# A change to a kernel

A Trainium2 kernel in Tile. Each change is traced through the code before it is run; then its result is given, and at the end why.

## The inputs

From the reference program:

~~~python
D_MODEL = 1024
BATCH = 1
SEQ = 128
DEPTH = 1
DEC_BATCH = 1
DEC_SEQ = 1024
PAST_LEN = 128
GRID_W = 64
N_HEADS_A = 8
HEAD_K = 128
HEAD_V = 128
D_A = N_HEADS_A * HEAD_V
N_GROUPS_B = 4
GROUP_B = 128
D_B = N_GROUPS_B * GROUP_B
CHUNK = 32
EPS = 1e-6
SPLITS = (D_A, 2 * D_A, 3 * D_A, 4 * D_A, 5 * D_A, 5 * D_A + D_B, 5 * D_A + 2 * D_B,
          5 * D_A + 2 * D_B + D_MODEL)
D_IN = 5 * D_A + 2 * D_B + 2 * D_MODEL
kernel_name = "hgrn2_fnet_gated_diffusion_step"
_drawn_inputs = setup_inputs
def setup_inputs(seed: int = 0) -> dict:
    key = jax.random.key(seed)
    ks = jax.random.split(key, 16)
    D = D_MODEL
    f32 = jnp.float32
    return {
        "x_prompt": jax.random.normal(ks[0], (BATCH, SEQ, D), f32),
        "x_sample": jax.random.normal(ks[1], (DEC_BATCH, DEC_SEQ, D), f32),
        "state_hgrn": 0.3 * jax.random.normal(ks[2], (DEC_BATCH, DEPTH, 2, N_HEADS_A, HEAD_K, HEAD_V), f32),
        "c": jax.random.normal(ks[3], (DEC_BATCH, D), f32),
        "c_ctx": jax.random.normal(ks[4], (D,), f32),
        "norm_w": 1.0 + 0.01 * jax.random.normal(ks[5], (DEPTH, D), f32),
        "w_ada": 0.5 * D ** -0.5 * jax.random.normal(ks[6], (DEPTH, D, 3 * D), f32),
        "b_ada": 0.02 * jax.random.normal(ks[7], (DEPTH, 3 * D), f32),
        "w_in": D ** -0.5 * jax.random.normal(ks[8], (DEPTH, D, D_IN), f32),
        "lb_raw": 0.5 * jax.random.normal(ks[9], (DEPTH, 2, D_A), f32),
        "gnorm_w": 1.0 + 0.01 * jax.random.normal(ks[10], (DEPTH, D_A), f32),
        "w_pa": D_A ** -0.5 * jax.random.normal(ks[11], (DEPTH, D_A, D), f32),
        "w_pb": D_B ** -0.5 * jax.random.normal(ks[12], (DEPTH, D_B, D), f32),
        "w_o": D ** -0.5 * jax.random.normal(ks[13], (DEPTH, D, D), f32),
        "final_norm_w": 1.0 + 0.01 * jax.random.normal(ks[14], (D,), f32),
    }
def setup_inputs(seed=0):
    import zlib
    import numpy as np
    out = dict(_drawn_inputs(seed))
    spreads = {}
    factors = {'state_hgrn': 200.0, 'norm_w': 16.872, 'gnorm_w': 200.0, 'final_norm_w': 179.858}
    for name, (base, spread) in spreads.items():
        noise = np.random.default_rng([zlib.crc32(name.encode()), seed]).standard_normal(out[name].shape)
        drawn = base * np.exp(spread * noise) if base else spread * noise
        out[name] = __import__('jax').numpy.asarray(drawn.astype(out[name].dtype))
    for name, factor in factors.items():
        out[name] = (out[name] * factor).astype(out[name].dtype)
    return out
~~~

## The kernel

This version passes the check below. Lines that stand in the diff are not repeated here, as marked.

~~~python
from contextlib import ExitStack
import numpy as np
import concourse.bass as bass
import concourse.tile as tile
from concourse import mybir
from concourse._compat import with_exitstack
from concourse.masks import make_identity
F32 = mybir.dt.float32
F32R = mybir.dt.float32r
I32 = mybir.dt.int32
AF = mybir.ActivationFunctionType
ALU = mybir.AluOpType
PSUM = bass.MemoryType.PSUM
P = 128
D = 1024
KT = D // P
LC = 128
LS = 1024
T = LC + LS
NCH = T // P
TW = 384
NT = T // TW
NH = 8
NG = 4
DEPTH = 1
GRID_W = 64
ROWS = LS // GRID_W
EPS = 1e-6
LEVELS = (1, 2, 4, 8, 16)
def view(ap, off, dims):
    return bass.AP(ap.tensor, ap.offset + off, [list(ap.ap[0])] + [list(d) for d in dims])
@with_exitstack
# ... lines 33 to 52 stand in the diff
    nc.vector.memset(ones, 1.0)
    eps = const.tile([P, 1], F32, name="eps")
    nc.vector.memset(eps, EPS)
    cv = const.tile([P, KT, 2], F32, name="cv")
    nc.sync.dma_start(cv, cvec)
    small = const.tile([P, KT * 2 * 3], F32, name="small")
    nc.sync.dma_start(small[:, 0:16], b_ada_c)
    nc.sync.dma_start(small[:, 16:24], norm_w)
    nc.sync.dma_start(small[:, 24:32], gnorm)
    nc.sync.dma_start(small[:, 32:48], lb_raw)
    b_col, nw_col, gn_col, lb_in = small[:, 0:16], small[:, 16:24], small[:, 24:32], small[:, 32:48]
    m_i = const.tile([P, len(LEVELS), 32], I32, name="m_i")
    nc.sync.dma_start(m_i, masks_i)
    m_d = const.tile([P, 32], F32, name="m_d")
    nc.sync.dma_start(m_d, mask_d)
    lb = const.tile([P, 16], F32, name="lb")
    omlb = const.tile([P, 16], F32, name="omlb")
    lbw = const.tile([P, 4, 16], F32, name="lbw")
    mx, ex, sm, cs = (lbw[:, i, :] for i in range(4))
    nc.vector.tensor_copy(mx, lb_in)
    nc.vector.tensor_tensor(out=ex, in0=lb_in, in1=mx, op=ALU.subtract)
    nc.scalar.activation(ex, ex, AF.Exp)
    nc.vector.reciprocal(sm, ex)
    nc.vector.tensor_tensor(out=cs, in0=ex, in1=sm, op=ALU.mult)
    nc.vector.tensor_tensor(out=lb, in0=cs, in1=cs, op=ALU.subtract)
    nc.vector.tensor_scalar(out=omlb, in0=lb, scalar1=-1.0, scalar2=1.0, op0=ALU.mult, op1=ALU.add)
# ... lines 79 to 97 stand in the diff
        for i, (sh, sl, mh, ml) in enumerate(pairs):
            nc.tensor.matmul(out, lhsT=sh, rhs=mh, start=i == 0, stop=False)
# ... lines 100 to 106 stand in the diff
            mm3(ps, [(hi[:, k, :], lo[:, k, :], h_hi[k][:, ts], h_lo[k][:, ts]) for k in range(KT)])
            evac(t, ts, ps)
    B_Q, B_FF, B_FB, B_ZA, B_U, B_ZB, B_GA, B_GB = 0, 8, 16, 24, 32, 36, 40, 48
    def silu_mul(pool, ps, out, gain=None):
        sg = pool.tile([P, TW], F32, tag="sg", name="sg", bufs=2)
        nc.scalar.activation(sg, ps, AF.Sigmoid)
        if gain is None:
# ... lines 114 to 125 stand in the diff
            lat = xs[k][:, LC:].rearrange("p (r c) -> p r c", c=GRID_W)
            if k < 4:
# ... lines 128 to 159 stand in the diff
            for g, ts in ((0, slice(0, LC)), (1, slice(LC, T))):
                nc.vector.scalar_tensor_tensor(out=xs[k][:, ts], in0=xs[k][:, ts], scalar=ab[:, g:g + 1],
                                               in1=rstd[:, ts], op0=ALU.mult, op1=ALU.mult)
# ... lines 163 to 171 stand in the diff
                mm3(ps, [(h_hi[k][:, cs_], h_lo[k][:, cs_], hi[:, k, :], lo[:, k, :]) for k in range(KT)])
                vo = vp.tile([P, 256], F32, tag="vo", name="vo")
# ... lines 174 to 180 stand in the diff
        nc.sync.dma_start(xd, ctx_dft)
        sd = fc.tile([P, 4, 2, 257], F32, name="sd")
        nc.sync.dma_start(sd, seq_dft)
        sr = fc.tile([1, 257], F32, name="sr")
        nc.sync.dma_start(sr, sign_row)
        for g in range(NG):
            u = fp.tile([P, T], F32, name="u")
            def ev_u(t, ts, ps):
                nc.vector.tensor_copy(u[:, ts], ps)
            project(B_U + g, ev_u)
            zs = fp.tile([P, T], F32, name="zs")
            def ev_z(t, ts, ps):
                silu_mul(fp, ps, zs[:, ts])
            project(B_ZB + g, ev_z)
            yf = fp.tile([P, T], F32, name="yf")
            vc = scan_ps()
            nc.tensor.matmul(vc[:, :2 * P], lhsT=u[:, :LC], rhs=cd, start=True, stop=True)
            vcs = fp.tile([P, 2, P], F32, name="vcs")
            nc.scalar.copy(vcs, vc[:, :2 * P])
            yc = scan_ps()
            for i in range(2):
                nc.tensor.matmul(yc[:, :P], lhsT=vcs[:, i, :], rhs=xd[:, i, :], start=i == 0, stop=i == 1)
            nc.vector.tensor_tensor(out=yf[:, :LC], in0=yc[:, :P], in1=zs[:, :LC], op=ALU.mult)
            pm = fp.tile([P, 2, 513], F32, name="pm")
            ul = u[:, LC:]
            nc.vector.tensor_tensor(out=pm[:, 0, 1:512], in0=ul[:, 1:512], in1=view(u, LC + 1023, [[-1, 511]]), op=ALU.add)
            nc.vector.tensor_tensor(out=pm[:, 1, 1:512], in0=ul[:, 1:512], in1=view(u, LC + 1023, [[-1, 511]]), op=ALU.subtract)
            nc.vector.tensor_copy(pm[:, 0, 0:513:512], ul[:, 0:513:512])
            fo = fp.tile([P, 4, 256], F32, name="fo")
            nc.vector.tensor_tensor(out=fo[:, 0, :], in0=pm[:, 0, 0:256], in1=view(pm, 512, [[-1, 256]]), op=ALU.add)
            nc.vector.tensor_tensor(out=fo[:, 1, :], in0=pm[:, 0, 0:256], in1=view(pm, 512, [[-1, 256]]), op=ALU.subtract)
            nc.vector.tensor_tensor(out=fo[:, 2, 1:256], in0=pm[:, 1, 1:256], in1=view(pm, 513 + 511, [[-1, 255]]), op=ALU.subtract)
            nc.vector.tensor_tensor(out=fo[:, 3, 1:256], in0=pm[:, 1, 1:256], in1=view(pm, 513 + 511, [[-1, 255]]), op=ALU.add)
            nc.vector.memset(fo[:, 2, 0:1], 0.0)
            nc.vector.tensor_copy(fo[:, 3, 0:1], pm[:, 1, 256:257])
            vf = fp.tile([P, 4, 2, P], F32, name="vf")
            for f in range(4):
                ps = scan_ps()
                for i in range(2):
                    nc.tensor.matmul(ps[:, i * P:(i + 1) * P], lhsT=fo[:, f, i * P:(i + 1) * P], rhs=cd[:, f // 2, :],
                                     start=True, stop=True)
                nc.scalar.copy(vf[:, f], ps[:, :2 * P])
            ps = scan_ps()
            nc.tensor.matmul(ps[0:1, :P], lhsT=pm[:, 0, 256:257], rhs=cd[:, 0, :], start=True, stop=True)
            v256 = fp.tile([1, P], F32, name="v256")
            nc.scalar.copy(v256, ps[0:1, :P])
            for odd in range(2):
                n = 256 if odd else 257
                pe, po = scan_ps(), scan_ps()
                for i in range(2):
                    nc.tensor.matmul(pe[:, :n], lhsT=vf[:, odd, i, :], rhs=sd[:, odd, i, :n], start=i == 0,
                                     stop=i == 1 and odd == 1)
                if not odd:
                    nc.tensor.matmul(pe[:, :n], lhsT=v256, rhs=sr, start=False, stop=True)
                for i in range(2):
                    nc.tensor.matmul(po[:, :n], lhsT=vf[:, 2 + odd, i, :], rhs=sd[:, 2 + odd, i, :n], start=i == 0, stop=i == 1)
                os_ = fp.tile([P, 257], F32, name="os_")
                nc.scalar.copy(os_[:, :n], po[:, :n])
                r0 = 0 if odd else 1
                nu = 256 if odd else 255
                nc.vector.tensor_tensor(out=view(yf, LC + odd, [[2, n]]), in0=pe[:, :n], in1=os_[:, :n], op=ALU.subtract)
                nc.vector.tensor_tensor(out=view(yf, LC + 1024 - 2 * r0 - odd, [[-2, nu]]), in0=pe[:, r0:r0 + nu],
# ... lines 243 to 261 stand in the diff
        S = s1.tile([P, 2, KT, P], F32, name="S")
        nc.sync.dma_start(S[:, 0, 0, :], state[0, hd])
        nc.sync.dma_start(S[:, 1, KT - 1, :], state[1, hd])
        for d in range(2):
            def ev_f(t, ts, ps):
                nc.scalar.activation(ff[:, d, ts], ps, AF.Sigmoid)
            project((B_FB if d else B_FF) + hd, ev_f)
            i = d * 8 + hd
            nc.vector.tensor_scalar(out=ff[:, d, :], in0=ff[:, d, :], scalar1=omlb[:, i:i + 1], scalar2=lb[:, i:i + 1],
                                    op0=ALU.mult, op1=ALU.add)
            nc.vector.tensor_scalar(out=kk[:, d, :], in0=ff[:, d, :], scalar1=-1.0, scalar2=1.0, op0=ALU.mult, op1=ALU.add)
        def ev_q(t, ts, ps):
            silu_mul(s2, ps, q[:, ts])
        project(B_Q + hd, ev_q)
# ... lines 276 to 281 stand in the diff
        nc.vector.tensor_tensor(out=k0, in0=kk[:, 0, :], in1=kk[:, 1, :], op=ALU.add)
        a32 = s1.tile([P, NCH, 32], F32, name="a32")
        att = s1.tile([P, NCH, P], F32, name="att")
        kk2 = kk.rearrange("p d t -> p (d t)")
        qq2 = qq.rearrange("p d t -> p (d t)")
        ff2 = ff.rearrange("p d t -> p (d t)")
        def grow(m):
            dims = [[2 * m, T // (2 * m)], [T + m, 2], [1, m]]
            for x, off, step in ((qq2, T + m, -(T + m)), (kk2, m, T - m)):
                xv = view(x, 0, dims)
                nc.vector.tensor_tensor(out=xv, in0=xv, in1=view(ff2, off, [[2 * m, T // (2 * m)], [step, 2], [0, m]]),
                                        op=ALU.mult)
            fv = [view(ff2, o, [[T, 2], [2 * m, T // (2 * m)]]) for o in (0, m)]
            nc.vector.tensor_tensor(out=fv[0], in0=fv[0], in1=fv[1], op=ALU.mult)
        for m in (0,) + LEVELS:
            ps = scan_ps()
            if m:
                km = s2.tile([P, T], F32, name="km")
                dims = [[2 * m, T // (2 * m)], [T + m, 2], [1, m]]
                nc.scalar.copy(km.rearrange("p (b i m) -> p b i m", i=2, m=m), view(kk2, 0, dims))
            for c in range(NCH):
                for j in range(4):
                    t0 = c * P + 32 * j
                    if m == 0:
                        lhsT, rhs = k0[:, t0:t0 + 32], q[:, t0:t0 + 32]
                    else:
                        dims = [[2 * m, 16 // m], [T + m, 2], [1, m]]
                        lhsT, rhs = km[:, t0:t0 + 32], view(qq2, t0, dims)
                    nc.tensor.matmul(ps[32 * j:32 * j + 32, c * 32:c * 32 + 32], lhsT=lhsT, rhs=rhs, start=True, stop=True)
            pv = ps[:, :NCH * 32].rearrange("p (c t) -> p c t", t=32)
            if m == 0:
                nc.vector.tensor_tensor(out=a32, in0=pv, in1=m_d.unsqueeze(1).broadcast_to([P, NCH, 32]), op=ALU.mult)
            else:
                nc.vector.copy_predicated(out=a32, mask=m_i[:, LEVELS.index(m), :].unsqueeze(1).broadcast_to([P, NCH, 32]),
                                          data=pv)
                grow(m)
        ps = scan_ps()
        for c in range(NCH):
            for j in range(4):
                t0, t1 = c * P + 32 * j, c * P + 32 * (j ^ 1)
                nc.tensor.matmul(ps[32 * j:32 * j + 32, c * 32:c * 32 + 32], lhsT=kk[:, j % 2, t0:t0 + 32],
                                 rhs=qq[:, 1 - j % 2, t1:t1 + 32], start=True, stop=True)
        for j in range(4):
            r = slice(32 * j, 32 * j + 32)
            nc.scalar.copy(att[r, :, r], a32[r])
            o = 32 * (j ^ 1)
            nc.scalar.copy(att[r, :, o:o + 32], ps[r, :NCH * 32].rearrange("p (c t) -> p c t", t=32))
        grow(32)
        for c0, c1 in ((0, 5), (5, 9)):
            ps = scan_ps()
            for c in range(c0, c1):
                for j in range(2):
                    t0, t1 = c * P + 64 * j, c * P + 64 * (1 - j)
                    nc.tensor.matmul(ps[64 * j:64 * j + 64, (c - c0) * 64:(c - c0) * 64 + 64], lhsT=kk[:, j, t0:t0 + 64],
                                     rhs=qq[:, 1 - j, t1:t1 + 64], start=True, stop=True)
            for j in range(2):
                r = slice(64 * j, 64 * j + 64)
                nc.scalar.copy(att[r, c0:c1, 64 * (1 - j):64 * (1 - j) + 64],
                               ps[r, :(c1 - c0) * 64].rearrange("p (c t) -> p c t", t=64))
        grow(64)
        ns = s1.tile([P, 2, P], F32, name="ns")
        jobs = [(0, 0), (1, 0)]
        for j in range(KT - 1):
            jobs += [(0, 1 + j), (1, KT - j)]
        for b in range(0, len(jobs), 4):
            kt_ps = scan_ps()
            for n, (d, c) in enumerate(jobs[b:b + 4]):
                nc.tensor.transpose(kt_ps[:, n * P:(n + 1) * P], in_=kk[:, d, c * P:(c + 1) * P], identity=ident)
            kt_sb = s2.tile([P, 4, P], F32, name="kt_sb")
            nc.scalar.copy(kt_sb, kt_ps)
            kv = scan_ps()
            for n, (d, c) in enumerate(jobs[b:b + 4]):
                nc.tensor.matmul(kv[:, n * P:(n + 1) * P], lhsT=kt_sb[:, n, :], rhs=vt[:, c, :], start=True, stop=True)
            for n, (d, c) in enumerate(jobs[b:b + 4]):
                kvn = kv[:, n * P:(n + 1) * P]
                if c == 0:
                    nc.vector.tensor_copy(ns[:, d, :], kvn)
                else:
                    j = c - 1
                    nc.vector.scalar_tensor_tensor(out=S[:, d, j + (-1 if d else 1), :], in0=S[:, d, j, :],
                                                   scalar=ff[:, d, c * P:c * P + 1], in1=kvn, op0=ALU.mult, op1=ALU.add)
        for d in range(2):
            nc.sync.dma_start(new_state[hd, d], ns[:, d, :])
        ss = s2.tile([P, NCH], F32, name="ss")
        o_ps = []
        for g in range(3):
            ps = scan_ps()
            o_ps.append(ps)
            for c in range(3 * g, 3 * g + 3):
                oc = ps[:, (c - 3 * g) * P:(c - 3 * g + 1) * P]
                nc.tensor.matmul(oc, lhsT=att[:, c, :], rhs=vt[:, c, :], start=True, stop=c == 0)
                if c:
                    for d in range(2):
                        nc.tensor.matmul(oc, lhsT=qq[:, 1 - d, c * P:(c + 1) * P], rhs=S[:, d, c - 1, :], start=False,
                                         stop=d == 1)
            sq = s2.tile([P, 3, P], F32, name="sq")
            nc.scalar.activation(sq, ps[:, :TW], AF.Square)
            nc.vector.tensor_reduce(out=ss[:, 3 * g:3 * g + 3], in_=sq, axis=mybir.AxisListType.X, op=ALU.add)
        nc.scalar.activation(ss, ss, AF.Sqrt, bias=eps, scale=1.0 / P)
        nc.vector.reciprocal(ss, ss)
        for g in range(3):
            on = s2.tile([P, 3, P], F32, name="on")
            nc.vector.tensor_tensor(out=on, in0=o_ps[g][:, :TW].rearrange("p (c v) -> p c v", v=P),
                                    in1=ss[:, 3 * g:3 * g + 3].unsqueeze(2).broadcast_to([P, 3, P]), op=ALU.mult)
            yt = scan_ps()
            for c in range(3):
                nc.tensor.transpose(yt[:, c * P:(c + 1) * P], in_=on[:, c, :], identity=ident)
# ... lines 389 to 457 stand in the diff
        for c in range(NCH):
# ... lines 459 to 467 stand in the diff
                pr_ = o2.tile([P, 512], F32, name="pr_")
                for i in range(2):
                    nc.sync.dma_start(pr_[64 * i:64 * i + 64, :], pos_row_t[2 * (c - 1) + i].partition_broadcast(64))
# ... lines 471 to 488 stand in the diff
    freqs = (1.0 / (np.float32(10000.0) ** (np.arange(nf, dtype=f) / f(nf)))).astype(f)
    def emb(n):
        a = np.arange(n, dtype=f)[:, None] * freqs[None, :]
        return np.concatenate([np.sin(a), np.cos(a)], axis=-1).astype(f)
    row, col = emb(ROWS), emb(GRID_W)
    def chan(e):
        return np.ascontiguousarray(e.T.reshape(4, P, -1).transpose(1, 0, 2))
    s = np.arange(P)[:, None] % 32
    t = np.arange(32)[None, :]
    masks = np.stack([((s // m) ^ 1) == (t // m) for m in LEVELS], 1).astype(np.int32)
    mask_d = (s == t).astype(f)
    def trig(fn, n, num):
        return fn(2 * np.pi * (np.asarray(n) % num) / num)
    i = np.arange(P)
    ch = np.stack([trig(np.cos, np.outer(i, i), P), trig(np.sin, np.outer(i, i), P)], 1)
    cx = np.stack([trig(np.cos, np.outer(i, i), P), -trig(np.sin, np.outer(i, i), P)], 1) / P
    tt, r = np.arange(256)[:, None], np.arange(257)[None, :]
    scale = 1.0 / np.sqrt(LS * P)
    sign = np.where(r % 2, -1.0, 1.0) * scale
    tabs = [trig(np.cos, tt * 2 * r, LS), trig(np.cos, tt * (2 * r + 1), LS),
            trig(np.sin, tt * 2 * r, LS), trig(np.sin, tt * (2 * r + 1), LS)]
    tabs = [x * scale for x in tabs]
    tabs[3][0, :] = sign
# ... lines 512 to 518 stand in the diff
    def col(v):
        return v.reshape(-1, P).T
    def blocks(w, width=P):
        kt, n = w.shape[0] // P, w.shape[1] // width
        return w.reshape(kt, P, n, width).transpose(2, 1, 0, 3)
    w = w_in[0]
    A, B = D, D // 2
    names = dict(q=(0, A), ff=(A, 2 * A), fb=(2 * A, 3 * A), vi=(3 * A, 4 * A), zA=(4 * A, 5 * A), u=(5 * A, 5 * A + B),
                 zB=(5 * A + B, 5 * A + 2 * B), gA=(5 * A + 2 * B, 6 * A + 2 * B), gB=(6 * A + 2 * B, 7 * A + 2 * B))
    part = {k: w[:, a:b] for k, (a, b) in names.items()}
    w_ch = np.concatenate([blocks(part[k]) for k in ("q", "ff", "fb", "zA", "u", "zB", "gA", "gB")], 0)
    ada = w_ada[0]
# ... lines 531 to 539 stand in the diff
    import concourse.bacc as bacc
    from concourse.bass_utils import run_bass_kernel_spmd
    arrays = {k: np.ascontiguousarray(v) for k, v in _layout(**{k: np.asarray(v) for k, v in inputs.items()}).items()}
    arrays.update({k: np.ascontiguousarray(v) for k, v in _constants().items()})
    nc = bacc.Bacc("TRN2", target_bir_lowering=False, num_devices=1)
    args = {k: nc.dram_tensor(f"in_{k}", a.shape, mybir.dt.from_np(a.dtype), kind="ExternalInput").ap()
            for k, a in arrays.items()}
    args["y"] = nc.dram_tensor("out_y", (T, D), F32, kind="ExternalOutput").ap()
    args["new_state"] = nc.dram_tensor("out_state", (NH, 2, P, P), F32, kind="ExternalOutput").ap()
    with tile.TileContext(nc) as tc:
        diffusion_step(tc, **args)
    res = run_bass_kernel_spmd(nc, [{f"in_{k}": a for k, a in arrays.items()}], core_ids=[0]).results[0]
    out = res["out_y"]
    st = res["out_state"].transpose(1, 0, 2, 3).reshape(1, 1, 2, NH, P, P)
    return out[:LC].reshape(1, LC, D), out[LC:].reshape(1, LS, D), np.ascontiguousarray(st)
~~~

## The check

Each version is built for the chip and then run in the instruction-level simulator with its race detector on. The run must end, and the outputs must be finite and agree with the reference within bounds. A version can fail by a data race, a semaphore race, a deadlock, NaN or inf, wrong values, a read of memory that it has not written, or a refusal by the build. The simulator fills memory that was never written with NaN and refuses most reads of bytes that still belong to an earlier tile. Tile gives a tile its slot at its first write; tiles of one tag take their slots in the order in which the code first writes them, while other ready work may be reordered; a deadlock over slots is found when the kernel is built.

## Change 1, to the kernel above

~~~diff
--- before.py
+++ after.py
@@ -33,20 +33,28 @@
 def diffusion_step(ctx: ExitStack, tc: tile.TileContext, xT, x_tok, w_ch, w_v, w_ada, w_ada_gt,
                    w_pab, w_o, state, cvec, b_ada_c, b_gt, norm_w, lb_raw, gnorm, fnorm,
                    pos_row_c, pos_col_c, pos_row_t, pos_col_t, masks_i, mask_d, chan_dft, ctx_dft,
-                   seq_dft, sign_row, y, new_state):
+                   seq_dft, sign_row, sel, y, new_state):
     nc = tc.nc
-    const = ctx.enter_context(tc.tile_pool(name="const", bufs=1))
+    def pool(name, bufs, **kw):
+        return tc.tile_pool(name=name, bufs=bufs, reuse_waits="tile", **kw)
+    const = ctx.enter_context(pool("const", 1))
     dram = ctx.enter_context(tc.tile_pool(name="dram", bufs=1, space=bass.MemoryType.DRAM))
-    ps_d = ctx.enter_context(tc.tile_pool(name="ps_d", bufs=3, space=PSUM))
-    ps_s = ctx.enter_context(tc.tile_pool(name="ps_s", bufs=5, space=PSUM))
+    banks = {}
+    def open_psum(dense, scan):
+        stack = ExitStack()
+        banks["d"] = stack.enter_context(pool("ps_d", dense, space=PSUM))
+        banks["s"] = stack.enter_context(pool("ps_s", scan, space=PSUM))
+        return stack
+    psum = open_psum(6, 2)
     v_dr = dram.tile([NH, P, NCH, P], F32, name="v_dr")
     ya_dr = dram.tile([NH, P, T], F32, name="ya_dr")
     yb_dr = dram.tile([NG, P, T], F32, name="yb_dr")
+    gt_dr = dram.tile([2, D], F32, name="gt_dr")
     g_dr = dram.tile([2, KT, P, T], F32, name="g_dr")
     def dense_ps():
-        return ps_d.tile([P, 512], F32, tag="d", name="d_ps")
+        return banks["d"].tile([P, 512], F32, tag="d", name="d_ps")
     def scan_ps():
-        return ps_s.tile([P, 512], F32, tag="s", name="s_ps")
+        return banks["s"].tile([P, 512], F32, tag="s", name="s_ps")
     ident = const.tile([P, P], F32, name="ident")
     make_identity(nc, ident)
     ones = const.tile([P, P], F32, name="ones")
@@ -79,19 +87,28 @@
     sc = const.tile([P, KT, 2], F32, name="sc")
     nc.scalar.activation(sc, cv, AF.Sigmoid)
     nc.vector.tensor_tensor(out=sc, in0=sc, in1=cv, op=ALU.mult)
+    sc32 = const.tile([P, KT, 32], F32, name="sc32")
+    nc.vector.memset(sc32, 0.0)
+    nc.vector.tensor_copy(sc32[:, :, 0:2], sc)
+    sl = const.tile([P, 2], F32, name="sl")
+    nc.sync.dma_start(sl, sel)
+    def gemv(out, wa, n):
+        for k in range(KT):
+            j = k % 4
+            nc.tensor.matmul(out[32 * j:32 * j + 32, :n], lhsT=sc32[:, k, :], rhs=wa[:, k, :], start=k < 4, stop=k >= 4)
     ph1 = ExitStack()
-    hp = ph1.enter_context(tc.tile_pool(name="hp", bufs=1))
-    wp = ph1.enter_context(tc.tile_pool(name="wp", bufs=3))
-    gp = ph1.enter_context(tc.tile_pool(name="gp", bufs=2))
+    hp = ph1.enter_context(pool("hp", 1))
+    wp = ph1.enter_context(pool("wp", 3))
+    gp = ph1.enter_context(pool("gp", 2))
     h_hi = [hp.tile([P, T], F32R, name=f"h_hi{k}") for k in range(KT)]
     h_lo = [hp.tile([P, T], F32R, name=f"h_lo{k}") for k in range(KT)]
-    def load_w(src, n_kt, width, pool, tag, lo_engine=None):
-        raw = pool.tile([P, n_kt, width], F32, tag=tag + "r", name="w_raw", bufs=2)
+    def load_w(src, n_kt, width, pool, raws=2):
+        raw = pool.tile([P, KT, width], F32, tag="wr", name="w_raw", bufs=raws)[:, :n_kt, :]
         nc.sync.dma_start(raw, src)
-        hi = pool.tile([P, n_kt, width], F32R, tag=tag + "h", name="w_hi")
+        hi = pool.tile([P, KT, width], F32R, tag="wh", name="w_hi")[:, :n_kt, :]
         nc.scalar.copy(hi, raw)
-        lo = pool.tile([P, n_kt, width], F32R, tag=tag + "l", name="w_lo")
-        (lo_engine or nc.gpsimd).tensor_tensor(out=lo, in0=raw, in1=hi.bitcast(F32), op=ALU.subtract)
+        lo = pool.tile([P, KT, width], F32R, tag="wl", name="w_lo")[:, :n_kt, :]
+        nc.gpsimd.tensor_tensor(out=lo, in0=raw, in1=hi.bitcast(F32), op=ALU.subtract)
         return hi, lo
     def mm3(out, pairs):
         n = len(pairs)
@@ -100,7 +117,7 @@
             nc.tensor.matmul(out, lhsT=sh, rhs=ml, start=False, stop=False)
             nc.tensor.matmul(out, lhsT=sl, rhs=mh, start=False, stop=i == n - 1)
     def project(blk, evac):
-        hi, lo = load_w(w_ch[blk], KT, P, wp, "w")
+        hi, lo = load_w(w_ch[blk], KT, P, wp)
         for t in range(NT):
             ts = slice(t * TW, (t + 1) * TW)
             ps = dense_ps()[:, :TW]
@@ -114,12 +131,19 @@
             nc.vector.tensor_tensor(out=out, in0=ps, in1=sg, op=ALU.mult)
         else:
             nc.vector.scalar_tensor_tensor(out=out, in0=ps, scalar=gain, in1=sg, op0=ALU.mult, op1=ALU.mult)
-    with tc.tile_pool(name="st", bufs=1) as st, tc.tile_pool(name="st2", bufs=2) as st2:
-        xs = [st.tile([P, T], F32, name=f"xs{k}") for k in range(KT)]
+    def gate(i, j):
+        def ev(t, ts, ps):
+            go = gp.tile([P, TW], F32, name="go")
+            nc.scalar.activation(go, ps, AF.Sigmoid)
+            nc.sync.dma_start(g_dr[i, j, :, ts], go)
+        project((B_GB if i else B_GA) + j, ev)
+    gates = [(i, j) for j in range(KT) for i in range(2)]
+    with pool("st", 1, side="right") as st, pool("st2", 2, side="right") as st2:
         prow = st.tile([P, 4, ROWS], F32, name="prow")
         pcol = st.tile([P, 4, GRID_W], F32, name="pcol")
         nc.sync.dma_start(prow, pos_row_c)
         nc.sync.dma_start(pcol, pos_col_c)
+        xs = [st.tile([P, T], F32, name=f"xs{k}") for k in range(KT)]
         ssum = st.tile([P, T], F32, name="ssum")
         for k in range(KT):
             nc.sync.dma_start(xs[k], xT[:, k, :])
@@ -128,32 +152,42 @@
                 pos = prow[:, k, :].unsqueeze(2).broadcast_to([P, ROWS, GRID_W])
             else:
                 pos = pcol[:, k - 4, :].unsqueeze(1).broadcast_to([P, ROWS, GRID_W])
-            nc.gpsimd.tensor_tensor(out=lat, in0=lat, in1=pos, op=ALU.add)
+            (nc.vector if k % 2 else nc.gpsimd).tensor_tensor(out=lat, in0=lat, in1=pos, op=ALU.add)
             if k == 0:
                 nc.scalar.activation(ssum, xs[k], AF.Square)
-            else:
-                sq = st2.tile([P, T], F32, name="sq")
-                nc.scalar.activation(sq, xs[k], AF.Square)
-                nc.vector.tensor_tensor(out=ssum, in0=ssum, in1=sq, op=ALU.add)
+                continue
+            sq = st2.tile([P, T], F32, name="sq")
+            for ts in [slice(t * TW, (t + 1) * TW) for t in range(NT)] if k == KT - 1 else [slice(0, T)]:
+                nc.scalar.activation(sq[:, ts], xs[k][:, ts], AF.Square)
+                nc.vector.tensor_tensor(out=ssum[:, ts], in0=ssum[:, ts], in1=sq[:, ts], op=ALU.add)
+        ms = scan_ps()
+        for c in range(NCH):
+            nc.tensor.matmul(ms[:, c:c + 1], lhsT=ssum[:, c * P:(c + 1) * P], rhs=ones[:, 0:1], start=True, stop=True)
+        rs = st.tile([P, NCH], F32, name="rs")
+        nc.scalar.activation(rs, ms[:, :NCH], AF.Sqrt, bias=eps, scale=1.0 / D)
+        nc.vector.reciprocal(rs, rs)
         rstd = st.tile([P, T], F32, name="rstd")
         for t in range(NT):
-            ts = slice(t * TW, (t + 1) * TW)
-            ps = scan_ps()[:, :TW]
-            nc.tensor.matmul(ps, lhsT=ones, rhs=ssum[:, ts], start=True, stop=True)
-            nc.scalar.activation(rstd[:, ts], ps, AF.Sqrt, bias=eps, scale=1.0 / D)
-            nc.vector.reciprocal(rstd[:, ts], rstd[:, ts])
+            rb = scan_ps()
+            for c in range(3):
+                dg = st2.tile([P, P], F32, name="dg")
+                nc.vector.tensor_scalar(out=dg, in0=ident, scalar1=rs[:, 3 * t + c:3 * t + c + 1], scalar2=None, op0=ALU.mult)
+                nc.tensor.matmul(rb[:, c * P:(c + 1) * P], lhsT=ones, rhs=dg, start=True, stop=True)
+            nc.scalar.copy(rstd[:, t * TW:(t + 1) * TW], rb[:, :TW])
         for k in range(KT):
+            wa = st2.tile([P, KT, 2 * P], F32, tag="wa", name="wa", bufs=3)
+            nc.sync.dma_start(wa, w_ada[k])
             mod = scan_ps()
+            gemv(mod, wa, 2 * P)
+            md = st2.tile([P, 2 * P], F32, name="md")
+            nc.scalar.copy(md, mod[:, :2 * P])
+            mc = scan_ps()
             for i in range(2):
-                wa = st2.tile([P, KT, P], F32, tag="wa", name="wa", bufs=3)
-                nc.sync.dma_start(wa, w_ada[2 * k + i])
-                for kk in range(KT):
-                    nc.tensor.matmul(mod[:, 2 * i:2 * i + 2], lhsT=wa[:, kk, :], rhs=sc[:, kk, :],
-                                     start=kk == 0, stop=kk == KT - 1)
+                nc.tensor.matmul(mc[:, 2 * i:2 * i + 2], lhsT=md[:, i * P:(i + 1) * P], rhs=sl[:, 0:2], start=True, stop=True)
             ab = st.tile([P, 4], F32, tag=f"ab{k}", name="ab")
-            nc.vector.tensor_scalar(out=ab[:, 0:2], in0=mod[:, 0:2], scalar1=b_col[:, 8 + k:9 + k], scalar2=1.0,
+            nc.vector.tensor_scalar(out=ab[:, 0:2], in0=mc[:, 0:2], scalar1=b_col[:, 8 + k:9 + k], scalar2=1.0,
                                     op0=ALU.add, op1=ALU.add)
-            nc.vector.tensor_scalar(out=ab[:, 2:4], in0=mod[:, 2:4], scalar1=b_col[:, k:k + 1], scalar2=None,
+            nc.vector.tensor_scalar(out=ab[:, 2:4], in0=mc[:, 2:4], scalar1=b_col[:, k:k + 1], scalar2=None,
                                     op0=ALU.add)
             nc.vector.tensor_scalar(out=ab[:, 0:2], in0=ab[:, 0:2], scalar1=nw_col[:, k:k + 1], scalar2=None,
                                     op0=ALU.mult)
@@ -163,9 +197,29 @@
                 nc.scalar.activation(h_hi[k][:, ts], xs[k][:, ts], AF.Identity, bias=ab[:, 2 + g:3 + g])
                 nc.vector.scalar_tensor_tensor(out=h_lo[k][:, ts], in0=xs[k][:, ts], scalar=ab[:, 2 + g:3 + g],
                                                in1=h_hi[k][:, ts].bitcast(F32), op0=ALU.add, op1=ALU.subtract)
-    with tc.tile_pool(name="vp", bufs=2) as vp:
+            if k == 0:
+                for _ in range(2):
+                    gate(*gates.pop(0))
+        for _ in range(2):
+            gate(*gates.pop(0))
+        for n in range(4):
+            wa = st2.tile([P, KT, 2 * P], F32, tag="wa", name="wa", bufs=3)
+            nc.sync.dma_start(wa, w_ada_gt[n])
+            bg = st2.tile([2, 2 * P], F32, name="bg")
+            nc.sync.dma_start(bg, b_gt[n].partition_broadcast(2))
+            mod = scan_ps()
+            gemv(mod, wa, 2 * P)
+            md = st2.tile([P, 2 * P], F32, name="md")
+            nc.scalar.copy(md, mod[:, :2 * P])
+            mr = scan_ps()
+            nc.tensor.matmul(mr[0:2, :2 * P], lhsT=sl[:, 0:2], rhs=md, start=True, stop=True)
+            nc.vector.tensor_tensor(out=bg, in0=bg, in1=mr[0:2, :2 * P], op=ALU.add)
+            nc.sync.dma_start(gt_dr[:, n * 2 * P:(n + 1) * 2 * P], bg)
+    psum.close()
+    psum = open_psum(3, 5)
+    with pool("vp", 2, side="right") as vp:
         for pr in range(NH // 2):
-            hi, lo = load_w(w_v[pr], KT, 256, vp, "v")
+            hi, lo = load_w(w_v[pr], KT, 256, vp)
             for c in range(NCH):
                 cs_ = slice(c * P, (c + 1) * P)
                 ps = dense_ps()[:, :256]
@@ -174,7 +228,7 @@
                 nc.vector.tensor_copy(vo, ps)
                 for i in range(2):
                     nc.sync.dma_start(v_dr[2 * pr + i, :, c, :], vo[:, i * P:(i + 1) * P])
-    with tc.tile_pool(name="fc", bufs=1) as fc, tc.tile_pool(name="fp", bufs=2) as fp:
+    with pool("fc", 1, side="right") as fc, pool("fp", 2, side="right") as fp:
         cd = fc.tile([P, 2, P], F32, name="cd")
         nc.sync.dma_start(cd, chan_dft)
         xd = fc.tile([P, 2, P], F32, name="xd")
@@ -243,19 +297,13 @@
                                         in1=os_[:, r0:r0 + nu], op=ALU.add)
             nc.vector.tensor_tensor(out=yf[:, LC:], in0=yf[:, LC:], in1=zs[:, LC:], op=ALU.mult)
             nc.sync.dma_start(yb_dr[g], yf)
-    s1 = ph1.enter_context(tc.tile_pool(name="s1", bufs=1))
-    s2 = ph1.enter_context(tc.tile_pool(name="s2", bufs=2))
-    def gate(i, j):
-        def ev(t, ts, ps):
-            go = gp.tile([P, TW], F32, name="go")
-            nc.scalar.activation(go, ps, AF.Sigmoid)
-            nc.sync.dma_start(g_dr[i, j, :, ts], go)
-        project((B_GB if i else B_GA) + j, ev)
-    def head(hd):
+    sc_pools = ExitStack()
+    s1 = sc_pools.enter_context(pool("s1", 1, side="right"))
+    s2 = sc_pools.enter_context(pool("s2", 2, side="right"))
+    def head_project(hd):
         ff = s2.tile([P, 2, T], F32, name="ff", bufs=1)
         kk = s1.tile([P, 2, T], F32, name="kk")
-        qq = s1.tile([P, 2, T], F32, name="qq")
-        q = s2.tile([P, T], F32, name="q")
+        q = s2.tile([P, T], F32, name="q", bufs=1)
         gz = s2.tile([P, T], F32, name="gz")
         vt = s2.tile([P, NCH, P], F32, name="vt")
         nc.sync.dma_start(vt, v_dr[hd])
@@ -276,6 +324,9 @@
         def ev_za(t, ts, ps):
             silu_mul(s2, ps, gz[:, ts], gn_col[:, hd:hd + 1])
         project(B_ZA + hd, ev_za)
+        return ff, kk, q, gz, vt, S
+    def head_scan(hd, ff, kk, q, gz, vt, S):
+        qq = s1.tile([P, 2, T], F32, name="qq")
         for d in range(2):
             nc.vector.tensor_tensor(out=qq[:, 1 - d, :], in0=q, in1=ff[:, d, :], op=ALU.mult)
         k0 = s1.tile([P, T], F32, name="k0")
@@ -389,69 +440,72 @@
             yo = s2.tile([P, TW], F32, name="yo")
             nc.vector.tensor_tensor(out=yo, in0=yt[:, :TW], in1=gz[:, g * TW:(g + 1) * TW], op=ALU.mult)
             nc.sync.dma_start(ya_dr[hd, :, g * TW:(g + 1) * TW], yo)
-    for hd in range(NH):
-        head(hd)
-        gate(0, hd)
-        gate(1, hd)
+    for hd in range(NH - 1):
+        head_scan(hd, *head_project(hd))
+        for _ in range(2):
+            if gates:
+                gate(*gates.pop(0))
+    last = head_project(NH - 1)
     ph1.close()
-    mp = ctx.enter_context(tc.tile_pool(name="mp", bufs=1))
-    merged = [mp.tile([P, T], F32, name=f"mg{j}") for j in range(KT)]
     NK = NH + NG
-    with tc.tile_pool(name="yp", bufs=1) as yp, tc.tile_pool(name="y2", bufs=2) as y2:
-        y_hi, y_lo = [], []
-        for k in range(NK):
-            yr = y2.tile([P, T], F32, name="yr")
-            nc.sync.dma_start(yr, ya_dr[k] if k < NH else yb_dr[k - NH])
-            hi = yp.tile([P, T], F32R, name=f"yh{k}")
-            lo = yp.tile([P, T], F32R, name=f"yl{k}")
-            nc.scalar.copy(hi, yr)
-            nc.vector.tensor_tensor(out=lo, in0=yr, in1=hi.bitcast(F32), op=ALU.subtract)
-            y_hi.append(hi)
-            y_lo.append(lo)
+    mp = ctx.enter_context(pool("mp", 1))
+    merged = mp.tile([P, KT, T], F32, name="merged")
+    ph2 = ExitStack()
+    y2 = ph2.enter_context(pool("y2", 2))
+    def load_y(yp, src, k):
+        yr = y2.tile([P, T], F32, tag="yr", name="yr", bufs=1)
+        nc.sync.dma_start(yr, src)
+        hi = yp.tile([P, T], F32R, name=f"yh{k}")
+        lo = yp.tile([P, T], F32R, name=f"yl{k}")
+        nc.scalar.copy(hi, yr)
+        nc.vector.tensor_tensor(out=lo, in0=yr, in1=hi.bitcast(F32), op=ALU.subtract)
+        return hi, lo
+    def branch(i, j, ks, ys):
+        hi, lo = load_w(w_pab[j, :, ks.start:ks.stop, :], len(ks), P, y2, raws=1)
+        gs = y2.tile([P, T], F32, name="gs")
+        nc.sync.dma_start(gs, g_dr[i, j])
+        for t in range(NT):
+            ts = slice(t * TW, (t + 1) * TW)
+            ps = dense_ps()[:, :TW]
+            mm3(ps, [(hi[:, k, :], lo[:, k, :], ys[k][0][:, ts], ys[k][1][:, ts]) for k in range(len(ks))])
+            if i == 1:
+                nc.vector.tensor_tensor(out=merged[:, j, ts], in0=gs[:, ts], in1=ps, op=ALU.mult)
+            else:
+                nc.vector.tensor_tensor(out=gs[:, ts], in0=gs[:, ts], in1=ps, op=ALU.mult)
+                nc.gpsimd.tensor_tensor(out=merged[:, j, ts], in0=merged[:, j, ts], in1=gs[:, ts], op=ALU.add)
+    ypb_stack = ExitStack()
+    ypb = ypb_stack.enter_context(pool("ypb", 1))
+    yb = [load_y(ypb, yb_dr[g], g) for g in range(NG)]
+    head_scan(NH - 1, *last)
+    for j in range(KT):
+        branch(1, j, range(NH, NK), yb)
+    ypb_stack.close()
+    sc_pools.close()
+    wo = []
+    def load_wo(p, k):
+        wr = y2.tile([P, T], F32, tag="yr", name="wr", bufs=1)
+        nc.sync.dma_start(wr[:, :D], w_o[k])
+        hi = p.tile([P, D], F32R, name=f"wh{k}")
+        lo = p.tile([P, D], F32R, name=f"wl{k}")
+        nc.scalar.copy(hi, wr[:, :D])
+        nc.gpsimd.tensor_tensor(out=lo, in0=wr[:, :D], in1=hi.bitcast(F32), op=ALU.subtract)
+        wo.append((hi, lo))
+    n_woa = 6
+    woa = ph2.enter_context(pool("woa", 1))
+    with pool("ypa", 1, side="right") as ypa:
+        ya = [load_y(ypa, ya_dr[k], k) for k in range(NH)]
         for j in range(KT):
-            hi, lo = load_w(w_pab[j], NK, P, y2, "w")
-            for t in range(NT):
-                ts = slice(t * TW, (t + 1) * TW)
-                gs = y2.tile([P, 2, TW], F32, name="gs")
-                for i in range(2):
-                    nc.sync.dma_start(gs[:, i, :], g_dr[i, j, :, ts])
-                for i, ks in enumerate((range(NH), range(NH, NK))):
-                    ps = dense_ps()[:, :TW]
-                    mm3(ps, [(hi[:, k, :], lo[:, k, :], y_hi[k][:, ts], y_lo[k][:, ts]) for k in ks])
-                    nc.vector.tensor_tensor(out=gs[:, i, :], in0=gs[:, i, :], in1=ps, op=ALU.mult)
-                nc.vector.tensor_tensor(out=merged[j][:, ts], in0=gs[:, 0, :], in1=gs[:, 1, :], op=ALU.add)
-    with tc.tile_pool(name="op", bufs=1) as op, tc.tile_pool(name="o2", bufs=2) as o2:
+            branch(0, j, range(NH), ya)
+            if 0 < j <= n_woa:
+                load_wo(woa, j - 1)
+    with pool("op", 1, side="right") as op, pool("o2", 2, side="right") as o2:
+        for k in range(n_woa, KT):
+            load_wo(op, k)
         gt = op.tile([P, 2, D], F32, name="gt")
-        bg = op.tile([P, D], F32, name="bg")
-        nc.sync.dma_start(bg, b_gt.partition_broadcast(P))
+        for g in range(2):
+            nc.sync.dma_start(gt[:, g, :], gt_dr[g].partition_broadcast(P))
         fw = op.tile([P, D], F32, name="fw")
         nc.sync.dma_start(fw, fnorm.partition_broadcast(P))
-        acc = op.tile([P, 2, D], F32, name="acc")
-        for k in range(KT):
-            wg = o2.tile([P, D], F32, name="wg")
-            nc.sync.dma_start(wg, w_ada_gt[k])
-            for g in range(2):
-                if k == 0:
-                    nc.vector.tensor_scalar(out=acc[:, g, :], in0=wg, scalar1=sc[:, k, g:g + 1], scalar2=None, op0=ALU.mult)
-                else:
-                    nc.vector.scalar_tensor_tensor(out=acc[:, g, :], in0=wg, scalar=sc[:, k, g:g + 1], in1=acc[:, g, :],
-                                                   op0=ALU.mult, op1=ALU.add)
-        for g in range(2):
-            for n in range(2):
-                ns_ = slice(n * 512, (n + 1) * 512)
-                ps = scan_ps()
-                nc.tensor.matmul(ps, lhsT=ones, rhs=acc[:, g, ns_], start=True, stop=True)
-                nc.vector.tensor_tensor(out=gt[:, g, ns_], in0=ps, in1=bg[:, ns_], op=ALU.add)
-        wo_hi, wo_lo = [], []
-        for k in range(KT):
-            wr = o2.tile([P, D], F32, name="wr")
-            nc.sync.dma_start(wr, w_o[k])
-            hi = op.tile([P, D], F32R, name=f"wh{k}")
-            lo = op.tile([P, D], F32R, name=f"wl{k}")
-            nc.scalar.copy(hi, wr)
-            nc.vector.tensor_tensor(out=lo, in0=wr, in1=hi.bitcast(F32), op=ALU.subtract)
-            wo_hi.append(hi)
-            wo_lo.append(lo)
         pc = op.tile([P, 512], F32, name="pc")
         for i in range(2):
             nc.sync.dma_start(pc[64 * i:64 * i + 64, :], pos_col_t)
@@ -459,9 +513,10 @@
             cs_ = slice(c * P, (c + 1) * P)
             mh = o2.tile([P, KT, P], F32R, name="mh")
             ml = o2.tile([P, KT, P], F32R, name="ml")
-            for k in range(KT):
-                nc.scalar.copy(mh[:, k, :], merged[k][:, cs_])
-                nc.gpsimd.tensor_tensor(out=ml[:, k, :], in0=merged[k][:, cs_], in1=mh[:, k, :].bitcast(F32), op=ALU.subtract)
+            for ks in [slice(k, k + 1) for k in range(KT)] if c == 0 else [slice(0, KT)]:
+                nc.scalar.copy(mh[:, ks, :], merged[:, ks, cs_])
+                nc.gpsimd.tensor_tensor(out=ml[:, ks, :], in0=merged[:, ks, cs_], in1=mh[:, ks, :].bitcast(F32),
+                                        op=ALU.subtract)
             xr = o2.tile([P, D], F32, name="xr")
             nc.sync.dma_start(xr, x_tok[cs_, :])
             if c:
@@ -471,18 +526,25 @@
                 nc.gpsimd.tensor_tensor(out=xr[:, :512], in0=xr[:, :512], in1=pr_, op=ALU.add)
                 nc.gpsimd.tensor_tensor(out=xr[:, 512:], in0=xr[:, 512:], in1=pc, op=ALU.add)
             xo = o2.tile([P, D], F32, name="xo")
+            sq = o2.tile([P, D], F32, name="sq")
+            s_ = o2.tile([P, 4], F32, name="s_")
             for n in range(2):
                 ns_ = slice(n * 512, (n + 1) * 512)
                 ps = dense_ps()
-                mm3(ps, [(mh[:, k, :], ml[:, k, :], wo_hi[k][:, ns_], wo_lo[k][:, ns_]) for k in range(KT)])
+                mm3(ps, [(mh[:, k, :], ml[:, k, :], wo[k][0][:, ns_], wo[k][1][:, ns_]) for k in range(KT)])
                 nc.vector.tensor_tensor(out=xo[:, ns_], in0=ps, in1=gt[:, 1 if c else 0, ns_], op=ALU.mult)
                 nc.vector.tensor_tensor(out=xo[:, ns_], in0=xo[:, ns_], in1=xr[:, ns_], op=ALU.add)
-            s_ = o2.tile([P, 2], F32, name="s_")
-            nc.scalar.activation(xr, xo, AF.Square, accum_out=s_[:, 0:1])
-            nc.scalar.activation(s_[:, 1:2], s_[:, 0:1], AF.Sqrt, bias=eps, scale=1.0 / D)
-            nc.vector.reciprocal(s_[:, 1:2], s_[:, 1:2])
-            nc.vector.scalar_tensor_tensor(out=xo, in0=xo, scalar=s_[:, 1:2], in1=fw, op0=ALU.mult, op1=ALU.mult)
-            nc.sync.dma_start(y[cs_, :], xo)
+                nc.scalar.activation(sq[:, ns_], xo[:, ns_], AF.Square, accum_out=s_[:, n:n + 1])
+            nc.vector.tensor_tensor(out=s_[:, 2:3], in0=s_[:, 0:1], in1=s_[:, 1:2], op=ALU.add)
+            nc.scalar.activation(s_[:, 3:4], s_[:, 2:3], AF.Sqrt, bias=eps, scale=1.0 / D)
+            nc.vector.reciprocal(s_[:, 3:4], s_[:, 3:4])
+            for n in range(2):
+                ns_ = slice(n * 512, (n + 1) * 512)
+                nc.vector.scalar_tensor_tensor(out=xo[:, ns_], in0=xo[:, ns_], scalar=s_[:, 3:4], in1=fw[:, ns_],
+                                               op0=ALU.mult, op1=ALU.mult)
+                nc.sync.dma_start(y[cs_, ns_], xo[:, ns_])
+    ph2.close()
+    psum.close()
 def _constants():
     f = np.float32
     nf = D // 4
@@ -512,7 +574,7 @@
     seq = np.stack([x.reshape(2, P, 257) for x in tabs]).transpose(2, 0, 1, 3)
     return dict(pos_row_c=chan(row), pos_col_c=chan(col), pos_row_t=row, pos_col_t=col, masks_i=masks, mask_d=mask_d,
                 chan_dft=ch.astype(f), ctx_dft=cx.astype(f), seq_dft=np.ascontiguousarray(seq).astype(f),
-                sign_row=sign.astype(f))
+                sign_row=sign.astype(f), sel=(i[:, None] % 32 == np.arange(2)[None, :]).astype(f))
 def _layout(x_prompt, x_sample, state_hgrn, c, c_ctx, norm_w, w_ada, b_ada, w_in, lb_raw, gnorm_w, w_pa, w_pb, w_o,
             final_norm_w):
     x = np.concatenate([x_prompt[0], x_sample[0]], 0)
@@ -531,9 +593,9 @@
     sh, scl = blocks(ada[:, :D]), blocks(ada[:, D:2 * D])
     return dict(
         xT=x.T.reshape(KT, P, T).transpose(1, 0, 2), x_tok=x, w_ch=w_ch, w_v=blocks(part["vi"], 256),
-        w_ada=np.stack([scl, sh], 1).reshape(2 * KT, P, KT, P), w_ada_gt=ada[:, 2 * D:].reshape(KT, P, D),
+        w_ada=np.concatenate([scl, sh], 3), w_ada_gt=blocks(ada[:, 2 * D:], 2 * P),
         w_pab=blocks(np.concatenate([w_pa[0], w_pb[0]], 0)), w_o=w_o[0].reshape(KT, P, D), state=state_hgrn[0, 0],
-        cvec=np.stack([col(c_ctx), col(c[0])], 2), b_ada_c=col(b_ada[0, :2 * D]), b_gt=b_ada[0, 2 * D:],
+        cvec=np.stack([col(c_ctx), col(c[0])], 2), b_ada_c=col(b_ada[0, :2 * D]), b_gt=b_ada[0, 2 * D:].reshape(4, 2 * P),
         norm_w=col(norm_w[0]), lb_raw=np.concatenate([col(lb_raw[0, 0]), col(lb_raw[0, 1])], 1), gnorm=col(gnorm_w[0]),
         fnorm=final_norm_w)
 def kernel(**inputs):
~~~

### Trace

1. The diff in order, facts only.
   - Helper `pool(...)` with `reuse_waits="tile"`; PSUM pools now come from `open_psum(6, 2)`, later `open_psum(3, 5)`; new DRAM tile `gt_dr`.
   - New const tiles `sc32` and `sl`, and `gemv` over four 32-partition output strips.
   - `load_w` uses full-KT tiles sliced to `n_kt`, tags `wr`, `wh`, `wl`.
   - `gate` moves up, before phase 1, with a new list `gates`.
   - Phase 1: RMS by token columns, `rs`, `dg`, `rb`; modulation by `gemv`, `md`, `mc`; two gates at `k == 0`, two after the loop; gate vector into `gt_dr`.
   - PSUM pools reopened; `vp`, `fc`, `fp`, `s1`, `s2` on the right side.
   - `head` split into `head_project` and `head_scan`; the last scan runs after `ph1.close()`.
   - Merge by `branch`; `w_o` loading moved; output stage works by halves.
   - Host: `sel`, `w_ada`, `w_ada_gt` and `b_gt` re-laid.

2. PSUM budget. 6 + 2 = 8 tiles of [P, 512] F32, 2 KiB each, then 3 + 5 = 8. The Trainium skill's PSUM page gives 8 banks of 2 KiB per partition, so both splits fit exactly. With two scan banks, does any part of phase 1 hold three? The modulation holds `mod` until `md` is copied, then `mc`; the `n` loop holds `mod`, then `mr`; `rb` is copied out each trip. At most two are live, so nothing jams.

3. `gemv`. k=0 writes strip 0:32 with start; k=3 writes 96:128 with start; k=4 returns to strip 0 without start; k=7 ends strip 3. Does the start of k=1 erase the accumulation state of k=0? The Trainium skill's PSUM page says a first matmul clears a bank only on the quadrants it writes, and each strip is one quadrant. The contraction is 128 rows each time, so these are not different row tiles. `sc32` is memset, then columns 0:2 are copied, so all 32 lhsT columns are defined and all 128 output rows are written before `nc.scalar.copy(md, mod[:, :2 * P])`. Closed.

4. `sel` is [128, 2], one where `i % 32` equals the column. So `mc = md.T @ sl` sums rows 32j+g over j. `np.concatenate([scl, sh], 3)` gives [8, P, 8, 256], scale first; `mc[:, 0:2]` takes bias `8 + k` plus 1 and `mc[:, 2:4]` takes bias `k`, as in the old code. `mr` has lhsT [128, 2], hence output [2, 256], added to `bg` [2, 256]. `gt_dr` row 0 is the context and row 1 the sample, matching `1 if c else 0`. Values agree.

5. RMS. `ms[:, c]` is the token-column sum for c=0..8. `dg = ident * rs[:, 3t+c]` is diagonal and `ones.T @ dg` broadcasts it: t=0 covers columns 0..2, t=2 covers 6..8. Each matmul is its own start-stop group in disjoint columns, and a clear removes bits, not data. `rstd` is fully written, 3 × 384 = 1152.

6. The early gates. Question: are all operands of `project` written when `gate` is called? The call sits at

   `if k == 0:` / `for _ in range(2):` / `gate(*gates.pop(0))`

   indented inside `for k in range(KT)`, directly after the writes `nc.scalar.activation(h_hi[k][:, ts], ...)` and the `h_lo[k]` write. `gate` calls `project`, whose matmuls are `mm3(ps, [(hi[:, k, :], lo[:, k, :], h_hi[k][:, ts], h_lo[k][:, ts]) for k in range(KT)])`. The comprehension has its own `k`, running 0..7.
   - Trip k=0 of the outer loop: writes made so far are `h_hi[0]` and `h_lo[0]`. Gate (0, 0), t=0, reads `h_hi[0]`, then `h_hi[1]`, and on to `h_hi[7]` with the `h_lo` partners.
   - Does any earlier line write `h_hi[1]`? The tiles are only declared as `hp.tile([P, T], F32R, name=f"h_hi{k}")`, and the only printed writes are in this loop, for the current k. `h_hi[1]` is written on trip k=1, which the code places after the gate.
   - Could reordering save it? Dependencies follow code order: the reads precede the writes, so the later write becomes write-after-read and is held behind the matmul, not before it. Moreover a tile gets its slot at its first write, and here the read precedes that.
   - Middle trip: k=4 calls no gate. Last trip: after k=7 the pair outside the loop finds all sixteen tiles written and is sound.

   Hence 14 of the 16 operand tiles of the first two gates are read before they hold anything. This is independent of schedule.

7. Gate count: 2 + 2 in phase 1 leaves 12; seven heads offer 14 calls under `if gates:`, so all 16 are issued. The list itself is consistent; only the first pair is placed too early.

8. Space in the head phase, bytes per partition. Left: `hp` 16 × 4608 = 73728; `wp` 2 × 4096 + 6 × 4096 = 32768; `gp` 3072; sum 109568. Right `s1`: 9216 + 8192 + 9216 + 4608 + 1152 + 4608 + 1024 = 38016. `s2`: 9216 + 4608 + 9216 + 9216 + 3072 + 9216 + 4096 + about 100 + 3 × 3072 = about 57950. Const is about 3600. Total is about 209130 against about 208 KiB usable by the Trainium skill's SBUF page. It fits by about 3.7 KB. After `ph1.close()`, `mp` 36864 + `y2` 34304 + `ypb` 36864 = 108032, below the left side it replaces.

9. Split head and merge. `qq` first appears in `head_scan`, and `ff`, `kk`, `q`, `S` pass through the return tuple. `branch(1, ...)` writes every `merged[:, j, ts]` before `branch(0, ...)` adds to it; the add runs on GpSimd with SBUF operands only. `wo` entries 0..5 load at j=1..6 and 6..7 from `op`, in order. In the output stage `s_[:, 0:1]` and `s_[:, 1:2]` are written by n=0 and n=1 before `s_[:, 2:3]` sums them. No fault here.

10. Weighing. The arithmetic, PSUM splits and space all close. The one fault is the gate pair on trip k=0, reading `h_hi[1..7]` and `h_lo[1..7]` before any write; it is certain and comes early. The forecast is a read of never-written memory, seen either when the slotless tile is referenced or when the bytes are read. A build-time refusal or a cycle report is the less likely label for the same fault.

Verdict before the run: it reads memory that it has not written, or goes out of bounds (chance of passing: 3 in 100).

### Result

The version read memory that it had not written, or went out of bounds.

~~~text
RuntimeError: Attempt to read data for sbuf tensor h_hi1_119 (id: 20) accessed memory that's uninitialized
~~~

## Trying a fix

Step 6 of the trace found this fault: `h_hi1_119` is `h_hi[1]`, which the first gate's `project` reads on trip `k == 0`, before trip 1 writes it. The repair places that pair after the loop with the other pair, still inside phase 1, so all sixteen operand tiles are written first.

~~~diff
--- before.py
+++ after.py
@@ -198,8 +198,5 @@
                 nc.vector.scalar_tensor_tensor(out=h_lo[k][:, ts], in0=xs[k][:, ts], scalar=ab[:, 2 + g:3 + g],
                                                in1=h_hi[k][:, ts].bitcast(F32), op0=ALU.add, op1=ALU.subtract)
-            if k == 0:
-                for _ in range(2):
-                    gate(*gates.pop(0))
-        for _ in range(2):
+        for _ in range(4):
             gate(*gates.pop(0))
         for n in range(4):
~~~

Every `h_hi` and `h_lo` tile is now written in code order before a gate reads it. Four gates leave twelve in `gates`, and seven heads can issue fourteen, so all sixteen still run. No tile is added; phase 1 totals about 200 KB per partition, within about 208 KiB. The remaining risk is a fault hidden so far in the reopened pools, the tight head phase or the late last scan. Chance of passing: 88 in 100.

The patched version passed the check.

The run confirms that the order was the fault and that the check finds no second one behind it; the patched version was not run on a chip. The patch cures the fault: the first pair of gates now reads finished tiles. It gives up the place of that pair at `k == 0`, and with it the early point in code order for its weight loads, which need no `h` tile. The other printed `gate` calls already follow the loop.

## Why change 1 failed

Rule, which the simulator enforces and Tile's dependencies by code order make decisive: a read placed before the first write of its bytes is not repaired by scheduling, since the later write is held behind it. Before the change the `gate` calls stood after `head(hd)`, long past the loop that writes the sixteen `h` tiles, and that position protected them.

On a chip (not run) the matmuls would read whatever SBUF held, so the sigmoid gates written to `g_dr[0, 0]` and `g_dr[1, 0]`, hence `merged` at `j = 0`, would be wrong.

The trace in hindsight. Step 6 decided it. The recount agrees: PSUM 6 + 2 and 3 + 5 banks; 16 gates as 2 + 2 + 12, now 4 + 12; left side 109568, `s1` 38016, `s2` about 57950 bytes, total about 209130 of about 212,800; `y2` 34304. The result settles the doubt in step 10, whether the build or the byte read would object: the build went through and the read failed. The trace named no second fault, and the pass of the patched version bears that out. It also supports steps 3, 5 and 8 on `gemv`, RMS and space, whose lines it leaves unchanged.

To carry over. When a call is hoisted into a loop that fills a list of tiles, check which list entries the callee reads in its own inner loop and whether every one is written by that trip.
